# A change to a kernel

A Trainium2 kernel in raw Bass for eight cores. Each change is traced through the code before it is run; then its result is given, and at the end why.

## The inputs

From the reference program:

~~~python
D_MODEL = 1024
BATCH = 4
SEQ = 4096
DEPTH = 2
DEC_BATCH = 128
DEC_SEQ = 8
PAST_LEN = 8192
PAGE_SIZE = 128
N_HEADS = 16
N_KV_HEADS = 2
HEAD_DIM = 64
GROUP = N_HEADS // N_KV_HEADS
ATTN_WIDTH = N_HEADS * HEAD_DIM
KV_WIDTH = N_KV_HEADS * HEAD_DIM
CONV_DIM = D_MODEL
CONV_GROUPS = 16
CONV_WIDTH = 3
WINDOW = 128
BLOCK = 128
N_BUCKETS = 32
MAX_DISTANCE = 128
D_FF = 4 * D_MODEL
N_BRANCH = 2
N_MOD = 6
RMS_EPS = 1e-6
NEG_INF = -1e30
PROJ_COLS = 3 * CONV_DIM + ATTN_WIDTH + 2 * KV_WIDTH + N_BRANCH * D_MODEL
SPLITS = (CONV_DIM, 2 * CONV_DIM, 3 * CONV_DIM, 3 * CONV_DIM + ATTN_WIDTH,
          3 * CONV_DIM + ATTN_WIDTH + KV_WIDTH, 3 * CONV_DIM + ATTN_WIDTH + 2 * KV_WIDTH)
kernel_name = "hybrid_conv_swa_sink_decoder_step"
def setup_inputs(seed: int = 0) -> dict:
    key = jax.random.key(seed)
    ks = jax.random.split(key, 26)
    def nrm(k, shape, scale):
        return jax.random.normal(k, shape, jnp.float32) * scale
    buf = min(WINDOW, PAST_LEN)
    return {
        "x_prompt": nrm(ks[0], (BATCH, SEQ, D_MODEL), 1.0),
        "x_sample": nrm(ks[1], (DEC_BATCH, DEC_SEQ, D_MODEL), 1.0),
        "c_prompt": nrm(ks[2], (BATCH, D_MODEL), 1.0),
        "c_sample": nrm(ks[3], (DEC_BATCH, D_MODEL), 1.0),
        "state_conv": nrm(ks[4], (DEPTH, DEC_BATCH, CONV_WIDTH - 1, CONV_DIM), 1.0),
        "cache_k": nrm(ks[5], (DEPTH, DEC_BATCH, buf, N_KV_HEADS, HEAD_DIM), 1.0),
        "cache_v": nrm(ks[6], (DEPTH, DEC_BATCH, buf, N_KV_HEADS, HEAD_DIM), 1.0),
        "w_ada": nrm(ks[7], (DEPTH, D_MODEL, N_MOD * D_MODEL), 0.3 * D_MODEL ** -0.5),
        "b_ada": nrm(ks[8], (DEPTH, N_MOD * D_MODEL), 0.02),
        "g_pre1": 1.0 + nrm(ks[9], (DEPTH, D_MODEL), 0.05),
        "w_in": nrm(ks[10], (DEPTH, D_MODEL, PROJ_COLS), D_MODEL ** -0.5),
        "conv_w": nrm(ks[11], (DEPTH, CONV_WIDTH, CONV_DIM), CONV_WIDTH ** -0.5),
        "w_br_conv": nrm(ks[12], (DEPTH, CONV_DIM, D_MODEL), CONV_DIM ** -0.5),
        "w_br_attn": nrm(ks[13], (DEPTH, ATTN_WIDTH, D_MODEL), ATTN_WIDTH ** -0.5),
        "w_o": nrm(ks[14], (DEPTH, D_MODEL, D_MODEL), D_MODEL ** -0.5),
        "sinks": nrm(ks[15], (DEPTH, N_HEADS), 0.5),
        "g_post1": 1.0 + nrm(ks[16], (DEPTH, D_MODEL), 0.05),
        "g_pre2": 1.0 + nrm(ks[17], (DEPTH, D_MODEL), 0.05),
        "w_ff1": nrm(ks[18], (DEPTH, D_MODEL, D_FF), D_MODEL ** -0.5),
        "w_ff2": nrm(ks[19], (DEPTH, D_FF, D_MODEL), D_FF ** -0.5),
        "g_post2": 1.0 + nrm(ks[20], (DEPTH, D_MODEL), 0.05),
        "rel_table": nrm(ks[21], (N_BUCKETS, N_HEADS), 0.5),
    }
~~~

## The kernel

This version passes the check below. Parts that the changes do not touch are left out, as marked.

~~~python
import math
from contextlib import ExitStack
import numpy as np
import concourse.bass as bass
import concourse.mybir as mybir
from concourse.bass_utils import run_bass_kernel_spmd
F32 = mybir.dt.float32
BF16 = mybir.dt.bfloat16
AF = mybir.ActivationFunctionType
ALU = mybir.AluOpType
NCORES = 8
D = 1024
NCH = 8
DEPTH = 2
NPB = 18
NSEQ = 16
# ... lines 17 to 64 left out
    def done(self, ins, *keys):
        ins.then_inc(self.sem, self.step)
        self.n += self.step
        for key in keys:
            assert key not in self.at, (self.name, key)
            self.at[key] = self.n
class Engine:
# ... lines 72 to 74 left out
    def wait_ge(self, sig, *key):
        if sig.counted is None:
            return
        v = sig.counted[key]
        if v > self.passed.get(sig.name, 0):
            self.passed[sig.name] = v
            self.e.wait_ge(sig.sem, v)
T = 384
NTILE = 6
NWSLOT = 11
PER_PASS = 69
W_CG, W_KV, W_Q, W_GATE, W_BG, W_BRC, W_BRA, W_WO, W_FF1, W_FF2 = 0, 8, 9, 13, 21, 25, 29, 33, 37, 53
# ... lines 87 to 93 left out
        self.t, self.group, self.side = t, t // 2, t % 2
        self.has_s = t == NTILE - 1
        self.Tp = 256 if self.has_s else 384
        self.slot = 1 + 3 * self.side
    def lo(self, l):
        return 128 if self.t == 0 and l == 1 else 0
# ... lines 100 to 103 left out
TL = [Tile(t) for t in range(NTILE)]
def slice_of(kind, m):
    if kind in ("cg", "xc"):
        return W_CG + m, 0 if kind == "cg" else 1
    if kind in ("k", "v"):
        return W_KV, 0 if kind == "k" else 1
    first = {"q": W_Q, "gate": W_GATE, "bg": W_BG, "brc": W_BRC, "bra": W_BRA, "wo": W_WO, "ff1": W_FF1}[kind]
    return first + m // 2, m % 2
def following(t, l):
    if l + 1 < DEPTH:
        return t, l + 1
    return (t + 2, 0) if t + 2 < NTILE else None
def norm_chain(t, l, which, at):
# ... lines 117 to 119 left out
    for c in range(NCH):
        out.append((at["res"][c], ("res", which, t, l, c)))
        if nxt and c > 1:
            out.append((at["res"][c], ("sq", pre) + nxt + (c - 2,)))
    if nxt:
        out += [(at["res"][7], ("sq", pre) + nxt + (6,)), (at["res"][7], ("sq", pre) + nxt + (7,))]
        out.append((at["pre"], ("rms", pre) + nxt))
        for c in range(NCH):
            out.append((at["nrm"][c], ("nrm", pre) + nxt + (c,)))
# ... lines 129 to 133 left out
def woven(units, extras):
    out, extras = [], list(extras)
    for end, steps in units:
        out += steps
        while extras and extras[0][0] <= end:
            out.append(extras.pop(0)[1])
    return out + [s for _, s in extras]
def dense_block(t, l, kinds, first=0):
    return [(first + i, [("dense", t, l, kind, m)]) for i, (kind, m) in enumerate(kinds)]
def head_block(t, l, kinds, first=0):
    four = tuple(kinds[:4])
    return [(first + 1, [("four", t, l, four, 0)]), (first + 3, [("four", t, l, four, 1)])] + dense_block(t, l, kinds[4:], first + 4)
def pair(t, l, kind, m):
    return [("four", t, l, ((kind, m), (kind, m + 1)), part) for part in range(2)]
def ff2_block(t, l, ms, first=0):
    out = []
    for i, m in enumerate(ms):
# ... lines 151 to 161 stand in the diff
        return [("sc",) + u + (kb,), ("ex",) + u + (kb,), ("pr",) + u + (kb,)]
    events = [score(units[0], 0), score(units[0], 1)]
    for i, u in enumerate(units):
        more = i + 1 < len(units)
        events.append(score(units[i + 1], 0) if more else [])
# ... lines 167 to 173 stand in the diff
        out.append(s)
        out += late
        late = []
        done += w
        while i < len(events) and done * len(events) >= (i + 0.5) * total:
            out += events[i][:-1]
# ... lines 180 to 182 left out
def make_plan():
    plan = [("sq", "pre1", 0, 0, c) for c in range(NCH)] + [("rms", "pre1", 0, 0)]
    plan += [("mod", 0, "sc1"), ("mod", 0, "sh1")]
# ... lines 186 to 188 left out
    cgxc = [(kind, m) for m in range(NCH) for kind in ("cg", "xc")]
    ff1 = [("ff1", m) for m in range(32)]
    for group in range(NTILE // 2):
        for l in range(DEPTH):
            a, b = 2 * group, 2 * group + 1
            def mods(n):
                return [("mod",) + MODS[l, n]] if group == 0 and (l, n) in MODS else []
            last = (group - 1, 1) if l == 0 else (group, 0)
            for t in (a, b):
                p = head_block(t, l, [("q", m) for m in range(6)])
# ... lines 199 to 205 stand in the diff
                if t == a:
                    extras = first_b if last[0] < 0 else norm_chain(2 * last[0] + 1, last[1], "post2", AT_GATE)
# ... lines 208 to 216 stand in the diff
                p += dense_block(t, l, [("bra", m) for m in range(NCH)], 4)
                wo = [(13, pair(t, l, "wo", 0))]
                for m in range(2, NCH):
                    wo.append((12 + m, [("dense", t, l, "wo", m)] + ([("stat", "post1", t, l, m - 2)])))
                wo[-1][1].append(("stat", "post1", t, l, 6))
                plan += woven(p + wo, norm_chain(a, l, "post1", AT_WO) if t == b else [])
            plan += mods(4)
            for t in (a, b):
                plan += woven(head_block(t, l, ff1[:20]), norm_chain(b, l, "post1", AT_FF1) if t == a else [])
            plan += mods(5)
            for t in (a, b):
                plan += woven(dense_block(t, l, ff1[20:]) + ff2_block(t, l, range(2), 12), [])
            plan += mods(6)
            for t in (a, b):
                plan += woven(ff2_block(t, l, range(2, 4)), [])
            plan += mods(7)
            for t in (a, b):
                plan += woven(ff2_block(t, l, range(4, 8)), norm_chain(a, l, "post2", AT_FF2) if t == b else [])
            plan += mods(8)
    b = NTILE - 1
    end = {"rms": 0, "res": (0,) * 8}
    return plan + [s for _, s in norm_chain(b, DEPTH - 1, "post2", end)]
PLAN = make_plan()
def weight_order():
    out, seen = [], set()
    def use(key):
        if key not in seen:
            seen.add(key)
            out.append(key)
    for s in PLAN:
        if s[0] == "mod":
            for i in range(4):
                use(("mod", s[1], s[2], i))
        elif s[0] == "dense":
            use(("pass", TL[s[1]].group, s[2], slice_of(s[3], s[4])[0]))
        elif s[0] == "four":
            for kind, m in s[3]:
                use(("pass", TL[s[1]].group, s[2], slice_of(kind, m)[0]))
# ... lines 255 to 260 stand in the diff
    def din(name, shape):
        return nc.dram_tensor(name, list(shape), F32, kind="ExternalInput").ap()
    def dout(name, shape):
        return nc.dram_tensor(name, list(shape), F32, kind="ExternalOutput").ap()
    xin = din("xin", [NTILE, 128, NCH, T])
    xh_d = din("xh", [128, NCH, 128])
# ... lines 267 to 280 left out
    yout = dout("yout", [NTILE, 128, NCH, T])
# ... lines 282 to 288 left out
    def sb(name, shape, dt):
        return es.enter_context(nc.sbuf_tensor(name, list(shape), dt))
    signals = {}
    def signal(name, step=1):
        s = Signal(es.enter_context(nc.semaphore(name)), name, step, None if counts is None else counts[name])
        signals[name] = s
        return s
    xT = [sb("xT%d" % s, [128, NCH, T], F32) for s in range(2)]
    hu = [sb("hu%d" % s, [128, NCH * T + NCH * (T + 2)], BF16) for s in range(2)]
    big = [sb("big%d" % s, [128, 32, T], BF16) for s in range(2)]
    sqr2 = sb("sqr2", [128, 4, T], BF16)
    sqr = [sqr2[:, 2 * s:2 * s + 2, :] for s in range(2)]
    tmpc = sqr2[:].rearrange("p a t -> p (a t)").bitcast(F32).rearrange("p (u t) -> p u t", u=2)
    rstd = [sb("rstd%d" % s, [128, T], F32) for s in range(2)]
    hb = [h[:, 0:NCH * T].rearrange("p (c t) -> p c t", c=NCH) for h in hu]
    u_p = [h[:, NCH * T:NCH * T + NCH * (T + 2)].rearrange("p (c t) -> p c t", c=NCH) for h in hu]
    mixed = [h[:, 0:2 * NCH * T].bitcast(F32).rearrange("p (c t) -> p c t", c=NCH) for h in hu]
    att = sb("att", [128, 5120], F32)
# ... lines 307 to 309 left out
    xpre = [att[:, 0:NCH * T].rearrange("p (c t) -> p c t", c=NCH),
            big[0][:, 8:24, :].rearrange("p c t -> p (c t)").bitcast(F32).rearrange("p (c t) -> p c t", c=NCH)]
    tmpn = att[:, 3072:4608].rearrange("p (u t) -> p u t", u=4)
    kvout = [None, att[:, 4608:4864], att[:, 4864:5120]]
    bdmf = att[:, 0:128]
    identf = att[:, 128:256]
# ... lines 316 to 321 left out
    bflat = big[1].rearrange("p c t -> p (c t)")
    xh = bflat[:, 3072:5120].bitcast(F32).rearrange("p (c t) -> p c t", c=NCH)
    hh = bflat[:, 5120:6144].rearrange("p (c t) -> p c t", c=NCH)
    sqh = bflat[:, 6144:7168].rearrange("p (c t) -> p c t", c=NCH)
    rstdh = bflat[:, 7168:7424].bitcast(F32)
    cgh = bflat[:, 7424:7456].bitcast(F32).rearrange("p (c t) -> p c t", c=NCH)
    tmph = bflat[:, 7680:9728].bitcast(F32).rearrange("p (c t) -> p c t", c=NCH)
# ... lines 329 to 335 stand in the diff
    pack = sb("pack", [128, 361], F32)
    vecsT, cinT, es_t, hmask = pack[:, 0:208], pack[:, 208:344], pack[:, 344:360], pack[:, 360:361]
    u_s = sb("u_s", [128, NCH, NSEQ, 10], BF16)
    ustl = sb("ustl", [128, NCH, 32], F32)
    utail = sb("utail", [128, NCH, 2], F32)
    ucarry = sb("ucarry", [128, DEPTH, NCH, 2], BF16)
# ... lines 342 to 348 stand in the diff
    pall = es.enter_context(nc.psum_tensor("pall", [128, 4096], F32))
    BANK_D, BANK_O = 6, 7
    def bank(i):
        return pall[:, i * 512:(i + 1) * 512]
    ps_full = signal("ps_full")
# ... lines 354 to 359 stand in the diff
    xh_here, pack_here, setup_here = signal("xh_here", 16), signal("pack_here", 16), signal("setup_here", 16)
    ck_here, cv_here, sc_here = signal("ck_here", 16), signal("cv_here", 16), signal("sc_here", 16)
    y_out = [[signal("y_out%d%d" % (s, h), 16) for h in range(4)] for s in range(2)]
    kv_out, cache_out, convp_out, convs_out = signal("kv_out", 16), signal("cache_out", 16), signal("convp_out", 16), signal("convs_out", 16)
    def wsource(key):
        if key[0] == "mod":
            return w_ada[key[1], PARTS[key[2]][1] // 2 + key[3]]
        _, _, l, i = key
        if i < W_BRC:
            return w_in[l, i]
        if i < W_BRA:
            return w_brc[l, i - W_BRC]
        if i < W_WO:
            return w_bra[l, i - W_BRA]
        if i < W_FF1:
            return w_o[l, i - W_WO]
        if i < W_FF2:
            return w_ff1[l, i - W_FF1]
        return w_ff2[l, i - W_FF2]
    def wview(k, kch):
        return wslot[:, k % NWSLOT, :].rearrange("p (c e) -> p c e", c=kch)
    def row(gofs, l):
        return l * 104 + gofs
    def lo_of(which, t, l):
        return 0 if which == "pre1" else TL[t].lo(l)
    def x_of(which, t, l):
        return xpre[TL[t].side] if which == "pre1" and l == 0 and t >= 2 else xT[TL[t].side]
    def wait_x(eng, which, t, l, c):
        if which == "pre1" and l == 0:
            if t >= 2:
                eng.wait_ge(xpre_here[TL[t].side][c // 4], t)
            else:
                eng.wait_ge(x_here[TL[t].side][c // 4], t)
# ... lines 393 to 396 left out
    def square_of(which, t, m):
        s = TL[t].side
        if which == "post1":
            return big[s][:, 16 + m, :]
        if which == "pre2":
            return big[s][:, 24 + m, :]
        if which == "pre1":
            return big[s][:, m, :]
        return sqr[s][:, m % 2, :]
    AFFINE = {"pre1": (0, 1), "pre2": (3, 4)}
    GAIN = {"wo": (2, "ga1", "post1"), "ff2": (5, "ga2", "post2")}
# ... lines 408 to 413 stand in the diff
    last_unit = {key: [u for u in att_units if (u[0] // 2, u[1]) == key][-1] for key in first_unit}
    def tensor_program(pe):
        emptied = {}
        ring = {"dense": 0}
        held = {"attention": False}
        def next_bank():
            ring["dense"] += 1
            return 2 + ring["dense"] % 4 if held["attention"] else ring["dense"] % 6
        def claim(b):
            if b in emptied:
                pe.wait_ge(emptied[b][0], *emptied[b][1])
        def mm(out, lhsT, rhs, start, stop, **kw):
            return pe.e.matmul(out, lhsT=lhsT, rhs=rhs, start=start, stop=stop, **kw)
        def slice_here(k):
            pe.wait_ge(w_here[k % NWSLOT], k)
        def h_ready(which, t, l, c):
            pe.wait_ge(v_norm, "hb", which, t, l, c)
        def operand(kind, t, l, c, lo):
            s = TL[t].side
            if kind == "brc":
                pe.wait_ge(v_evac, "conv", t, l, c)
                return big[s][:, 16 + c, lo:T]
            if kind == "bra":
                pe.wait_ge(v_att, "fo", t, l, len(TL[t].units(l)) - 1)
                return big[s][:, 24 + c, lo:T]
            if kind == "wo":
                pe.wait_ge(v_evac, "merge", t, l, c)
                return big[s][:, c, lo:T]
            h_ready("pre2" if kind == "ff1" else "pre1", t, l, c)
            return hb[s][:, c, lo:T]
        def freed(kind, t, l, m):
            if kind == "xc":
                return (v_u, ("u", t, l, m))
            if kind in ("brc", "bra"):
                return (v_evac, (kind, t, l, m))
            if kind in ("wo", "ff2") and TL[t].has_s:
                return (v_evac, (kind, t, l, m))
# ... lines 451 to 453 left out
        def dense(t, l, kind, m):
# ... lines 455 to 467 left out
        def four(t, l, tiles, part):
            g = TL[t]
            if part == 0:
                held["four"] = [next_bank() for _ in tiles]
# ... lines 472 to 474 left out
                for (kind, m), b in zip(tiles, held["four"]):
# ... lines 476 to 484 left out
        def ff2(t, l, m, half):
# ... lines 486 to 529 left out
        def halo_norm():
            claim(BANK_O)
            for c in range(NCH):
                pe.wait_ge(a_sq, "h")
                ins = mm(bank(BANK_O)[:, 0:128], ones_m[:], sqh[:, c, :], c == 0, c == NCH - 1)
            ps_full.done(ins, ("h_stats",))
            emptied[BANK_O] = (a_norm, ("h_ln",))
        def halo_u():
            b = next_bank()
            claim(b)
            pe.wait_ge(a_norm, "hh")
            for part in range(2):
                for m in range(NCH):
                    k = WINDEX["pass", 0, 0, W_CG + m]
                    slice_here(k)
                    for c in range(NCH):
                        o = (part * NCH + m) * 2
                        ins = mm(bank(b)[:, o:o + 2], wview(k, 8)[:, c, part * 128:(part + 1) * 128], hh[:, c, 126:128], c == 0, c == NCH - 1)
            ps_full.done(ins, ("h_u",))
            bank_of["h_u"] = b
            emptied[b] = (v_u, ("h_u",))
        def halo_kv():
            b = next_bank()
            claim(b)
            k = WINDEX["pass", 0, 0, W_KV]
            wv = wview(k, 8)
            for c in range(NCH):
                mm(bank(b)[:, 0:128], wv[:, c, 0:128], hh[:, c, :], c == 0, c == NCH - 1)
            for c in range(NCH):
                ins = mm(bank(b)[:, 128:256], hh[:, c, :], wv[:, c, 128:256], c == 0, c == NCH - 1)
            ps_full.done(ins, ("h_kv",))
            bank_of["h_kv"] = b
            emptied[b] = (v_evac, ("h_v",))
        def stat(which, t, l, m):
            b = BANK_D + TL[t].side
            lo = lo_of(which, t, l)
            if m == 0:
                claim(b)
            pe.wait_ge(a_sq, which, t, l, m)
            ins = mm(bank(b)[:, lo:T], ones_m[:], square_of(which, t, m)[:, lo:T], m == 0, m == NCH - 1)
# ... lines 570 to 591 stand in the diff
            qv = big[g.side][:, 24 + 4 * quad:28 + 4 * quad, j * 128:(j + 1) * 128]
            if first_unit[g.group, l] == (t, l, n):
                held["attention"] = True
            claim(0)
            claim(1)
            pe.wait_ge(a_evac, "q", t, l, 4 * quad + 3)
            pe.wait_ge(a_evac, "k", t, l, 0)
            if g.side == 0 and j == 0 and g.group > 0:
                pe.wait_ge(v_u, "kvcopy", g.group - 1, l)
            if g.is_s(j) and kb == 0:
                pe.wait_ge(ck_here, l)
                for sq in range(NSEQ):
                    for gq in range(2):
                        p0, p1 = gq * 64, (gq + 1) * 64
                        ins = mm(bank(gq)[:, sq * 32:(sq + 1) * 32], kcT[p0:p1, sq, :], qv[p0:p1, :, sq * 8:sq * 8 + 8], True, True, skip_group_check=True)
            else:
                for gq in range(2):
                    p0, p1 = gq * 64, (gq + 1) * 64
                    ins = mm(bank(gq), kT[p0:p1, l, g.slot + j - 1 + kb, :], qv[p0:p1], True, True)
            ps_full.done(ins, ("sc", t, l, n, kb))
            emptied[0] = emptied[1] = (a_att, ("ex", t, l, n, kb))
        def weigh(t, l, n):
# ... lines 614 to 616 left out
            claim(BANK_D)
            for kb in range(2):
                pe.wait_ge(v_att, "pr", t, l, n, kb)
                for gq in range(2):
                    ins = mm(bank(BANK_D)[gq * 64:(gq + 1) * 64, :], ones64[:], pt[:, kb, gq], kb == 0, kb == 1)
            ps_full.done(ins, ("D", t, l, n))
            emptied[BANK_D] = (v_att, ("fd", t, l, n))
            claim(BANK_O)
            pe.wait_ge(v_evac, "v", t, l)
            if g.is_s(j):
                pe.wait_ge(cv_here, l)
                for gq in range(2):
                    mm(bank(BANK_O)[gq * 64:(gq + 1) * 64, :], vtm[:, l, 6, gq * 64:(gq + 1) * 64], pt[:, 1, gq], True, False, skip_group_check=True)
                po = bank(BANK_O).rearrange("p (c q) -> p c q", c=4)
# ... lines 631 to 641 left out
        def mod(l, part):
            b = next_bank()
            claim(b)
            pe.wait_ge(a_set, "scT")
            for i in range(4):
                k = WINDEX["mod", l, part, i]
                slice_here(k)
                wv = wview(k, 8)
                for mt in range(2):
                    m = 2 * i + mt
                    for c in range(NCH):
                        ins = mm(bank(b)[:, m * 17:(m + 1) * 17], wv[:, c, mt * 128:(mt + 1) * 128], scT[:, c, :], c == 0, c == NCH - 1)
                ps_full.done(ins, ("w", k), *([("mod", l, part)] if i == 3 else []))
            bank_of["mod", l, part] = b
            emptied[b] = (v_set, ("mod", l, part))
        pe.wait_ge(v_set, "rell")
        for kb in range(2):
            for b in range(4):
                pv = bank(4 * kb + b).rearrange("p (h i) -> p h i", i=32)
                for i in range(32):
                    o = (127, 255)[kb] - (32 * b + i)
                    lw = frevb0[:, o:o + 128] if o % 2 == 0 else frevb1[:, o - 1:o - 1 + 128]
                    mm(pv[:, :, i], lw, relh, True, False)
                    ins = mm(pv[:, :, i], lw, rell, False, True)
                ps_full.done(ins, ("E", kb, b))
                emptied[4 * kb + b] = (a_set, ("Etab", kb, b))
        pe.wait_ge(v_set, "ones")
        for s in PLAN:
            if s[0] == "dense":
                dense(*s[1:])
            elif s[0] == "four":
                four(*s[1:])
            elif s[0] == "ff2":
                ff2(*s[1:])
            elif s[0] == "v":
                v_tokens(*s[1:])
            elif s[0] == "kvout":
                kv_tokens(*s[1:])
            elif s[0] == "stat":
                stat(*s[1:])
# ... lines 682 to 689 stand in the diff
                weigh(*s[1:])
            elif s[0] == "mod":
                mod(*s[1:])
            elif s[0] == "h_norm":
                halo_norm()
            elif s[0] == "h_u":
# ... lines 696 to 698 left out
    def scalar_program(act):
# ... lines 700 to 707 left out
        def rms(which, t, l):
            s, lo = TL[t].side, lo_of(which, t, l)
            act.wait_ge(ps_full, "stats", which, t, l)
# ... lines 711 to 713 left out
            a_norm.done(e.activation(out=rstd[s][:, lo:T], in_=bank(BANK_D + s)[:, lo:T], func=AF.Ln, bias=epsc[:, 0:1]), ("ln", which, t, l))
            act.wait_ge(a_norm, "ln", which, t, l)
            a_norm.done(e.activation(out=rstd[s][:, lo:T], in_=rstd[s][:, lo:T], func=AF.Exp, scale=-0.5), ("rstd", which, t, l))
        def scaled(t, l, kind, m):
            g, lo = TL[t], TL[t].lo(l)
            kg, part, which = GAIN[kind]
            pv = bank(bank_of[kind, t, l, m])
            act.wait_ge(ps_full, kind, t, l, m)
            act.wait_ge(v_set, "der", l, part)
            a_sq.done(e.activation(out=square_of(which, t, m)[:, lo:T], in_=pv[:, lo:T], func=AF.Square), (which, t, l, m))
            a_evac.done(e.activation(out=mixed[g.side][:, m, lo:g.Tp], in_=pv[:, lo:g.Tp], func=AF.Identity, scale=der[:, l, kg, m, 0:1]), (kind, t, l, m))
        def evac(t, l, kind, m):
            g, lo, s = TL[t], TL[t].lo(l), TL[t].side
            if kind in ("xc", "brc", "bra"):
# ... lines 728 to 730 left out
            act.wait_ge(ps_full, kind, t, l, m)
            pv = bank(bank_of[kind, t, l, m])
            if kind == "cg":
                if m % 2 in tmpc_user:
                    act.wait_ge(v_u, "u", *tmpc_user[m % 2])
                tmpc_user[m % 2] = (t, l, m)
                ins = copy(tmpc[:, m % 2, :], pv[:, 0:T])
            elif kind == "k":
                if g.side == 1 and g.group > 0:
                    act.wait_ge(v_u, "kvcopy", g.group - 1, l)
# ... lines 741 to 752 left out
        def kv_block(l, j):
            act.wait_ge(ps_full, "kvout", l, j)
# ... lines 755 to 757 left out
        def exps(t, l, n, kb):
# ... lines 759 to 761 left out
            act.wait_ge(ps_full, "sc", t, l, n, kb)
# ... lines 763 to 769 left out
        def halo_norm():
            act.wait_ge(xh_here, "xh")
            a_sq.done(e.activation(out=sqh, in_=xh, func=AF.Square), ("h",))
            act.wait_ge(ps_full, "h_stats")
# ... lines 774 to 777 left out
            act.wait_ge(v_set, "der", 0, "sh1")
# ... lines 779 to 781 left out
        act.wait_ge(pack_here, "pack")
        a_set.done(e.activation(out=scT[:].rearrange("p c n -> p (c n)"), in_=cinT, func=AF.Silu), ("scT",))
        a_set.done(e.activation(out=es_t, in_=es_t, func=AF.Exp), ("es",))
        for kb in range(2):
            for b in range(4):
                act.wait_ge(ps_full, "E", kb, b)
                a_set.done(e.activation(out=Etab[:, kb, :, 32 * b:32 * b + 32], in_=bank(4 * kb + b).rearrange("p (h i) -> p h i", i=32), func=AF.Exp), ("Etab", kb, b))
        act.wait_ge(v_set, "eps")
        for s in PLAN:
# ... lines 791 to 809 left out
            elif s[0] == "h_u":
                act.wait_ge(ps_full, "h_u")
                a_evac.done(copy(cgh, bank(bank_of["h_u"])[:, 0:16].rearrange("p (c t) -> p c t", t=2)), ("h_cg",))
            elif s[0] == "h_kv":
                act.wait_ge(ps_full, "h_kv")
                a_evac.done(copy(kT[:, 0, 0, :], bank(bank_of["h_kv"])[:, 0:128]), ("h_k",))
    def vector_program(dve):
        e = dve.e
        tmpn_user, pt_user, held = {}, {}, {"ff1": None}
        def tt(out, a, b, op):
            return e.tensor_tensor(out=out, in0=a, in1=b, op=op)
        def cp(out, in_):
            return e.tensor_copy(out=out, in_=in_)
        def ts(out, in0, s, op):
            return e.tensor_scalar(out=out, in0=in0, scalar1=s, scalar2=None, op0=op)
# ... lines 825 to 828 left out
        def normed(which, t, l, c, i):
# ... lines 830 to 839 left out
            dve.wait_ge(v_set, "der", l, PART_OF[ka])
            dve.wait_ge(v_set, "der", l, PART_OF[kb])
# ... lines 842 to 844 left out
            if g.has_s:
                sv = seqs(tv[:, g.Tp:T])
                dve.wait_ge(v_norm, "t", which, t, l, c)
                dve.wait_ge(v_set, "der", l, PART_OF[ka])
                v_norm.done(tt(sv, sv, by_seq(l, ka, c), ALU.mult), ("ts", which, t, l, c))
                dve.wait_ge(v_norm, "ts", which, t, l, c)
                dve.wait_ge(v_set, "der", l, PART_OF[kb])
                v_norm.done(tt(seqs(hb[1][:, c, g.Tp:T]), sv, by_seq(l, kb, c), ALU.add), ("hb", which, t, l, c))
        def residual(which, t, l, c):
# ... lines 854 to 858 left out
            if g.has_s:
                dve.wait_ge(v_evac, kind, t, l, c)
            if which == "post1" and l == 0:
                dve.wait_ge(x_here[g.side][c // 4], t)
# ... lines 863 to 865 left out
        def scaled_sample(l, kind, m):
            t = NTILE - 1
            kg, part, _ = GAIN[kind]
            dve.wait_ge(a_evac, kind, t, l, m)
            v_evac.done(tt(seqs(mixed[1][:, m, 256:T]), seqs(bank(bank_of[kind, t, l, m])[:, 256:T]), by_seq(l, kg, m), ALU.mult), (kind, t, l, m))
        def gated(t, l, m):
            g = TL[t]
            dve.wait_ge(ps_full, "xc", t, l, m)
            dve.wait_ge(a_evac, "cg", t, l, m)
            pv, cg = bank(bank_of["xc", t, l, m]), tmpc[:, m % 2, :]
            if not g.has_s:
                v_u.done(tt(u_p[g.side][:, m, 2:2 + T], pv[:, 0:T], cg, ALU.mult), ("u", t, l, m))
                return
            Tp = g.Tp
            if m == 0:
                dve.wait_ge(sc_here, l)
                v_u.done(cp(u_s[:, :, :, 0:2], ustl[:].rearrange("p c (s r) -> p c s r", r=2)), ("us", l))
                if l > 0:
                    dve.wait_ge(convp_out, l - 1)
            v_u.done(tt(u_p[g.side][:, m, 2:2 + Tp], pv[:, 0:Tp], cg[:, 0:Tp], ALU.mult))
            v_u.done(tt(utail[:, m, :], pv[:, Tp - 2:Tp], cg[:, Tp - 2:Tp], ALU.mult))
            v_u.done(tt(u_s[:, m, :, 2:10], seqs(pv[:, Tp:T]), seqs(cg[:, Tp:T]), ALU.mult))
            dve.wait_ge(v_u, "us", l)
            v_u.done(tt(ustl[:, m, :].rearrange("p (s r) -> p s r", r=2), seqs(pv[:, Tp:T])[:, :, 6:8], seqs(cg[:, Tp:T])[:, :, 6:8], ALU.mult), ("u", t, l, m))
        def evac(t, l, kind, m):
            g, lo, s = TL[t], TL[t].lo(l), TL[t].side
            if kind == "xc":
                gated(t, l, m)
            elif kind == "brc":
                dve.wait_ge(ps_full, "brc", t, l, m)
                dve.wait_ge(a_evac, "gate", t, l, m)
                v_evac.done(tt(big[s][:, m, lo:T], bank(bank_of["brc", t, l, m])[:, lo:T], big[s][:, m, lo:T], ALU.mult), ("brc", t, l, m))
            elif kind == "bra":
                dve.wait_ge(ps_full, "bra", t, l, m)
                dve.wait_ge(a_evac, "gate", t, l, 8 + m)
                v_evac.done(tt(big[s][:, 8 + m, lo:T], bank(bank_of["bra", t, l, m])[:, lo:T], big[s][:, 8 + m, lo:T], ALU.mult), ("bra", t, l, m))
                dve.wait_ge(v_evac, "bra", t, l, m)
                v_evac.done(tt(big[s][:, m, lo:T], big[s][:, m, lo:T], big[s][:, 8 + m, lo:T], ALU.add), ("merge", t, l, m))
            elif kind == "wo" and g.has_s:
                scaled_sample(l, "wo", m)
            elif kind == "ff1":
                if held["ff1"]:
                    squared(*held["ff1"])
                held["ff1"] = (t, l, m)
        def squared(t, l, m):
            s, lo = TL[t].side, TL[t].lo(l)
            dve.wait_ge(a_evac, "ff1", t, l, m)
# ... lines 913 to 929 stand in the diff
            v_u.done(cp(ucarry[:, l], u_p[g.side][:, :, T:T + 2]), ("carry", t, l))
        def values(t, l):
            g = TL[t]
            dve.wait_ge(ps_full, "v", t, l)
            v_evac.done(cp(vtm[:, l, g.slot:g.slot + 3, :].rearrange("p a b -> p (a b)"), bank(bank_of["v", t, l])[:, 0:T]), ("v", t, l))
        def probs(t, l, n, kb):
# ... lines 936 to 938 left out
            if u in pt_user and pt_user[u] != (t, l, n):
                dve.wait_ge(ps_full, "O", *pt_user[u])
# ... lines 941 to 946 left out
            if g.is_s(j) and kb == 0:
                for gq in range(2):
                    ins = tt(out[:, gq].rearrange("p c (s i) -> p s c i", i=8), ev[:, gq * 512:(gq + 1) * 512].rearrange("p (s c i) -> p s c i", c=4, i=8),
                             tab[:, gq, :, 0:8].unsqueeze(1).to_broadcast([128, 16, 4, 8]), ALU.mult)
# ... lines 951 to 953 left out
            ins = tt(out, ev.rearrange("p (g c q) -> p g c q", g=2, c=4), tab, ALU.mult)
            v_att.done(ins, ("raw",) + name if masked else name)
            if masked:
                dve.wait_ge(v_att, "raw", *name)
                flat = out.rearrange("p g c q -> p (g c) q")
                if g.is_s(j):
                    v_att.done(tt(flat, flat, bdm[:].unsqueeze(1).to_broadcast([128, 8, 128]), ALU.mult), name)
                else:
                    v_att.done(ts(flat, flat, hmask, ALU.mult), name)
        def denominator(t, l, n):
            j, quad = TL[t].units(l)[n]
            dve.wait_ge(ps_full, "D", t, l, n)
            dve.wait_ge(a_set, "es")
            if TL[t].group == 2:
                dve.wait_ge(kv_out, l, 2)
            v_att.done(tt(rD[:, unit_index[t, l, n] % 2], bank(BANK_D).rearrange("p (c q) -> p c q", c=4),
                          es_t[:, l * 8 + 4 * quad:l * 8 + 4 * quad + 4].unsqueeze(2).to_broadcast([128, 4, 128]), ALU.add), ("fd", t, l, n))
        def attended(t, l, n):
            j, quad = TL[t].units(l)[n]
            dve.wait_ge(ps_full, "O", t, l, n)
# ... lines 974 to 990 stand in the diff
            dve.wait_ge(v_evac, "v", 2 * group + 1, l)
            dve.wait_ge(a_evac, "k", 2 * group + 1, l, 0)
            v_u.done(cp(vtm[:, l, 0, :], vtm[:, l, 6, :]))
            v_u.done(cp(kT[:, l, 0, :], kT[:, l, 6, :]), ("kvcopy", group, l))
        def mod(l, part):
            k, r, gofs, form = PARTS[part]
            dst = der[:, l, k]
            dve.wait_ge(ps_full, "mod", l, part)
            dve.wait_ge(pack_here, "pack")
            name = ("der", l, part)
            v_set.done(tt(dst, bank(bank_of["mod", l, part])[:, 0:NCH * 17].rearrange("p (m n) -> p m n", n=17),
                          vecsT[:, row(56, l) + r:row(56, l) + r + 8].unsqueeze(2).to_broadcast([128, NCH, 17]), ALU.add),
                       ("mod", l, part), *([name] if form == "b" else []))
            if form == "b":
                return
            gvec = vecsT[:, row(gofs, l):row(gofs, l) + 8].unsqueeze(2).to_broadcast([128, NCH, 17])
            dve.wait_ge(v_set, "mod", l, part)
            if form == "a":
                v_set.done(ts(dst, dst, 1.0, ALU.add), ("one", l, part))
                dve.wait_ge(v_set, "one", l, part)
            v_set.done(tt(dst, dst, gvec, ALU.mult), name)
        v_set.done(e.memset(epsc[:], EPS), ("eps",))
        v_set.done(e.memset(ones_m[:], 1.0 / 1024.0))
        v_set.done(e.memset(ones64[:], 1.0), ("ones",))
        v_set.done(e.memset(ucarry[:], 0.0), ("ucarry",))
        dve.wait_ge(setup_here, "setup")
        v_set.done(cp(relh, relx), ("relh",))
        v_set.done(cp(frevb0, frev[:, 0:382]))
# ... lines 1019 to 1025 stand in the diff
            if s[0] == "dense":
                evac(*s[1:])
            elif s[0] == "four" and s[4] == 1:
                for kind, m in s[3]:
                    evac(s[1], s[2], kind, m)
            elif s[0] == "ff2":
# ... lines 1032 to 1034 left out
                if s[4] == 1 and TL[s[1]].has_s:
                    scaled_sample(s[2], "ff2", s[3])
            elif s[0] == "v":
                values(*s[1:])
            elif s[0] == "res":
                residual(*s[1:])
            elif s[0] == "nrm":
                normed(*s[1:], i_norm)
# ... lines 1043 to 1048 stand in the diff
                probs(*s[1:])
            elif s[0] == "fd":
# ... lines 1051 to 1058 stand in the diff
                mod(*s[1:])
            elif s[0] == "h_norm":
                dve.wait_ge(xh_here, "xh")
                dve.wait_ge(a_norm, "h_rstd")
                v_norm.done(tt(tmph, xh, rstdh.unsqueeze(1).to_broadcast([128, NCH, 128]), ALU.mult), ("h_t",))
            elif s[0] == "h_u":
                dve.wait_ge(a_evac, "h_cg")
                v_u.done(tt(ucarry[:, 0], bank(bank_of["h_u"])[:, 16:32].rearrange("p (c t) -> p c t", t=2), cgh, ALU.mult), ("h_u",))
                dve.wait_ge(v_u, "h_u")
            elif s[0] == "h_kv":
                dve.wait_ge(a_evac, "h_k")
# ... lines 1070 to 1085 stand in the diff
            cs = slice(4 * half, 4 * half + 4)
            sig.done(e.dma_start(out=buf[:, cs, :], in_=xin[t, :, cs, :]), (t,))
        setup_here.done(e.dma_start(out=att[:, 0:655], in_=setup), ("setup",))
        pack_here.done(e.dma_start(out=pack[:], in_=lasting), ("pack",))
        for half in range(2):
            load(x_here[0][half], xT[0], 0, half)
        sp.wait_ge(w_here[7], 7)
        xh_here.done(e.dma_start(out=xh, in_=xh_d), ("xh",))
        for half in range(2):
            load(x_here[1][half], xT[1], 1, half)
        sc_here.done(e.dma_start(out=ustl[:].rearrange("p c t -> p (c t)"), in_=sconv[0]), (0,))
        for s in PLAN:
# ... lines 1098 to 1102 left out
            elif s[0] == "nrm" and s[1] == "pre1" and s[3] == 0 and s[2] >= 2 and s[4] == 7:
                t = s[2]
                for half in range(2):
                    for q in (2 * half, 2 * half + 1):
                        sp.wait_ge(y_out[TL[t].side][q], t - 2)
                    load(x_here[TL[t].side][half], xT[TL[t].side], t, half)
            elif s[0] == "res" and s[1] == "post2" and s[3] == 1 and s[4] % 2 == 1:
                t, c = s[2], s[4]
                sp.wait_ge(v_norm, "x", "post2", t, 1, c)
                y_out[TL[t].side][c // 2].done(e.dma_start(out=yout[t, :, c - 1:c + 1, :], in_=xT[TL[t].side][:, c - 1:c + 1, :]), (t,))
            elif s[0] == "ff2" and s[2] == 1 and s[3:] == (7, 1) and TL[s[1]].side == 0 and s[1] + 3 < NTILE:
                sp.wait_ge(ps_full, "ff2", s[1], 1, 7)
                for half in range(2):
                    load(xpre_here[1][half], xpre[1], s[1] + 3, half)
            elif s[0] == "kvout":
                l, j = s[1], s[2]
                sp.wait_ge(a_evac, "kvout", l, j)
                kv_out.done(e.dma_start(out=kvp[l] if j == 1 else kvsn[l], in_=kvout[j]), (l, j))
            elif s[0] == "carry" and s[1] == NTILE - 1:
                l = s[2]
                sp.wait_ge(v_u, "u", NTILE - 1, l, 7)
# ... lines 1124 to 1136 left out
        for s in range(2):
            for q in range(4):
                sp.wait_ge(y_out[s][q], NTILE - 2 + s)
    with es:
        with nc.Block() as block:
            @block.tensor
            def _(e):
                tensor_program(Engine(e))
            @block.scalar
            def _(e):
                scalar_program(Engine(e))
            @block.vector
            def _(e):
                vector_program(Engine(e))
            @block.gpsimd
            def _(e):
                gpsimd_program(Engine(e))
            @block.sync
            def _(e):
# ... lines 1156 to 1163 left out
def _prep(x_prompt, x_sample, c_prompt, c_sample, state_conv, cache_k, cache_v,
# ... lines 1165 to 1199 left out
    vecsT = np.ascontiguousarray(vecs.T)
# ... lines 1201 to 1207 left out
    for core in range(NCORES):
# ... lines 1209 to 1246 left out
    for core in range(NCORES):
# ... lines 1248 to 1270 left out
~~~

## The check

Each version is built for the chip and then run in the instruction-level simulator with its race detector on. The run must end, and the outputs must be finite and agree with the reference within bounds. A version can fail by a data race, a semaphore race, a deadlock, NaN or inf, wrong values, a read of memory that it has not written, or a refusal by the build. The simulator fills memory that was never written with NaN and refuses most reads of bytes that still belong to an earlier tile.

## Change 1, to the kernel above

~~~diff
--- before.py
+++ after.py
@@ -151,11 +151,27 @@
         out.append((first + 4 * i + 1, [("ff2", t, l, m, 0)] + ([("stat", "post2", t, l, m - 1)] if m else [])))
         out.append((first + 4 * i + 3, [("ff2", t, l, m, 1)]))
     return out
-def conv_block(t, l):
-    out = [("dense", t, l, "bg", 0)]
-    for m in range(1, NCH):
-        out += [("dense", t, l, "bg", m), ("conv", t, l, m - 1)]
-    return out + [("conv", t, l, 7)] + pair(t, l, "brc", 0) + [("dense", t, l, "brc", m) for m in range(2, NCH)]
+def conv_work(a, b, l, mods):
+    gates = [(t, m) for t in (a, b) for m in range(NCH)]
+    out, waiting = [("head", b, l)], []
+    def b_g():
+        t, m = gates.pop(0)
+        out.extend([("taps", t, l, m), ("dense", t, l, "bg", m)])
+        waiting.append(("conv", t, l, m))
+        if len(waiting) > 1:
+            out.append(waiting.pop(0))
+    for m in range(NCH):
+        out += [("dense", b, l, "cg", m), ("dense", b, l, "xc", m)]
+        for _ in range((1, 1, 2, 1, 2, 1, 1, 2)[m]):
+            b_g()
+    out += [("carry", b, l)] + mods
+    for m in range(NCH):
+        if gates:
+            b_g()
+        elif waiting:
+            out.append(waiting.pop(0))
+        out.append(("dense", a, l, "brc", m))
+    return out + pair(b, l, "brc", 0) + [("dense", b, l, "brc", m) for m in range(2, NCH)]
 def attention_events(a, b, l):
     units = [(t, l, n) for t in (a, b) for n in range(len(TL[t].units(l)))]
     def score(u, kb):
@@ -167,7 +183,7 @@
         events.append([("wd",) + u] + (score(units[i + 1], 1)[:1] if more else []) + [("fd",) + u] + (score(units[i + 1], 1)[1:] if more else []) + [("fo",) + u])
     return events
 def with_attention(work, events):
-    cost = [{"conv": 3, "mod": 10, "carry": 0}.get(s[0], 8) for s in work]
+    cost = [{"conv": 0, "taps": 0, "mod": 10, "carry": 0, "head": 0}.get(s[0], 8) for s in work]
     out, done, total, late = [], 0, sum(cost), []
     i = 0
     for s, w in zip(work, cost):
@@ -199,7 +215,7 @@
                 kv = [("dense", t, l, "k", 0), ("v", t, l)]
                 if TL[t].has_s:
                     kv += [("kvout", l, 1), ("kvout", l, 2)]
-                p += [(7, kv + ([("diag", group, l)] if t == b else []))] + dense_block(t, l, [("gate", m) for m in range(12)], 8)
+                p += [(7, kv)] + dense_block(t, l, [("gate", m) for m in range(12)], 8)
                 if t == 0 and l == 0:
                     p.append((19, [("h_kv",)]))
                 extras = []
@@ -208,9 +224,8 @@
                 plan += woven(p, extras)
             plan += mods(1)
             plan += [("dense", a, l, "q", m) for m in (6, 7)]
-            work = [("dense", a, l) + s for s in cgxc] + ([("h_u",)] if a == 0 and l == 0 else []) + [("carry", a, l)]
-            work += [("dense", b, l, "q", m) for m in (6, 7)] + [("dense", b, l) + s for s in cgxc] + [("carry", b, l)]
-            work += mods(2) + conv_block(a, l) + conv_block(b, l) + mods(3)
+            work = [("dense", a, l) + s for s in cgxc] + ([("h_u",)] if a == 0 and l == 0 else []) + [("head", a, l), ("carry", a, l)]
+            work += [("dense", b, l, "q", m) for m in (6, 7)] + conv_work(a, b, l, mods(2)) + mods(3)
             plan += with_attention(work, attention_events(a, b, l)) + [("kvcopy", group, l)]
             for t in (a, b):
                 p = dense_block(t, l, [("gate", m) for m in range(12, 16)])
@@ -255,6 +270,20 @@
         elif s[0] == "ff2":
             use(("pass", TL[s[1]].group, s[2], W_FF2 + 2 * s[3] + s[4]))
     return out
+def used_up(s):
+    if s[0] == "mod":
+        return [("mod", s[1], s[2], i) for i in range(4)]
+    if s[0] == "kvout":
+        return [("pass", NTILE // 2 - 1, s[1], W_KV)] if s[2] == 2 else []
+    if s[0] not in ("dense", "four", "ff2", "v") or TL[s[1]].side == 0:
+        return []
+    head = ("pass", TL[s[1]].group, s[2])
+    if s[0] == "v":
+        return [] if TL[s[1]].has_s else [head + (W_KV,)]
+    if s[0] == "ff2":
+        return [head + (W_FF2 + 2 * s[3] + s[4],)]
+    tiles = [s[3:]] if s[0] == "dense" else s[3] if s[4] == 1 else []
+    return [head + (slice_of(kind, m)[0],) for kind, m in tiles if kind not in ("k", "v") and slice_of(kind, m)[1] == 1]
 WORDER = weight_order()
 WINDEX = {key: k for k, key in enumerate(WORDER)}
 def emit(nc, counts):
@@ -329,7 +358,8 @@
     kT = sb("kT", [128, DEPTH, 7, 128], BF16)
     vtm = sb("vtm", [128, DEPTH, 7, 128], BF16)
     Etab = sb("Etab", [128, 2, 16, 128], BF16)
-    diag = sb("diag", [128, 24, 128], BF16)
+    cvout = sb("cvout", [128, 3, T], F32)
+    cvtmp = sb("cvtmp", [128, T], F32)
     der = sb("der", [128, DEPTH, 6, NCH, 17], F32)
     kcT = sb("kcT", [128, NSEQ, 128], BF16)
     vc = sb("vc", [128, NSEQ, 128], BF16)
@@ -342,7 +372,6 @@
     scT = sb("scT", [128, NCH, 17], BF16)
     ones_m = sb("ones_m", [128, 128], BF16)
     ones64 = sb("ones64", [128, 64], BF16)
-    identb = sb("identb", [128, 128], BF16)
     bdm = sb("bdm", [128, 128], BF16)
     epsc = sb("epsc", [128, 1], F32)
     wslot = sb("wslot", [128, NWSLOT, 8 * WCOLS], BF16)
@@ -354,6 +383,7 @@
     a_evac, a_sq, a_norm, a_att, a_set = signal("a_evac"), signal("a_sq"), signal("a_norm"), signal("a_att"), signal("a_set")
     v_evac, v_norm, v_u = signal("v_evac"), signal("v_norm"), signal("v_u")
     v_att, v_mlp, v_set = signal("v_att"), signal("v_mlp"), signal("v_set")
+    p_conv = signal("p_conv")
     w_here = [signal("w_here%d" % i, 16) for i in range(NWSLOT)]
     x_here = [[signal("x_here%d%d" % (s, h), 16) for h in range(2)] for s in range(2)]
     xpre_here = [[signal("xpre_here%d%d" % (s, h), 16) for h in range(2)] for s in range(2)]
@@ -408,6 +438,8 @@
     PART_OF = {0: "sc1", 1: "sh1", 3: "sc2", 4: "sh2"}
     bank_of = {}
     att_units = [s[1:] for s in PLAN if s[0] == "wd"]
+    taps_at = [s[1:] for s in PLAN if s[0] == "taps"]
+    taps_index = {s[1:]: i for i, s in enumerate([s for s in PLAN if s[0] == "taps"])}
     unit_index = {u: i for i, u in enumerate(att_units)}
     first_unit = {(t // 2, l): n for t, l, n in reversed(att_units)}
     first_unit = {key: [u for u in att_units if (u[0] // 2, u[1]) == key][0] for key in first_unit}
@@ -570,22 +602,6 @@
             if m == NCH - 1:
                 ps_full.done(ins, ("stats", which, t, l))
                 emptied[b] = (a_norm, ("ln", which, t, l))
-        def conv(t, l, m):
-            g = TL[t]
-            lo, Tp = g.lo(l), g.Tp
-            b = next_bank()
-            claim(b)
-            pe.wait_ge(v_u, "u", t, l, m)
-            pe.wait_ge(v_u, "carry", t, l)
-            pe.wait_ge(v_set, "diag", g.group, l)
-            for j in range(3):
-                ins = mm(bank(b)[:, lo:Tp], diag[:, j * 8 + m, :], u_p[g.side][:, m, lo + j:j + Tp], j == 0, j == 2)
-            if g.has_s:
-                for j in range(3):
-                    ins = mm(bank(b)[:, Tp:T].rearrange("p (s i) -> p s i", i=8), diag[:, j * 8 + m, :], u_s[:, m, :, j:j + 8], j == 0, j == 2)
-            ps_full.done(ins, ("conv", t, l, m))
-            bank_of["conv", t, l, m] = b
-            emptied[b] = (v_evac, ("conv", t, l, m))
         def scores(t, l, n, kb):
             g = TL[t]
             j, quad = g.units(l)[n]
@@ -682,8 +698,6 @@
             elif s[0] == "rms" and s[1] in ("pre1", "pre2"):
                 for m in range(NCH):
                     stat(*s[1:], m)
-            elif s[0] == "conv":
-                conv(*s[1:])
             elif s[0] == "sc":
                 scores(*s[1:])
             elif s[0] == "wd":
@@ -913,17 +927,18 @@
             v_mlp.done(tt(big[s][:, m, lo:T], big[s][:, m, lo:T], big[s][:, m, lo:T], ALU.mult), (t, l, m))
         def convolved(t, l, m):
             s, lo = TL[t].side, TL[t].lo(l)
-            dve.wait_ge(ps_full, "conv", t, l, m)
+            dve.wait_ge(p_conv, "conv", t, l, m)
             dve.wait_ge(a_evac, "bg", t, l, m)
-            v_evac.done(tt(big[s][:, 16 + m, lo:T], bank(bank_of["conv", t, l, m])[:, lo:T], big[s][:, 16 + m, lo:T], ALU.mult), ("conv", t, l, m))
+            v_evac.done(tt(big[s][:, 16 + m, lo:T], cvout[:, taps_index[t, l, m] % 3, lo:T], big[s][:, 16 + m, lo:T], ALU.mult), ("conv", t, l, m))
+        def head(t, l):
+            if t > 0:
+                dve.wait_ge(v_u, "carry", t - 1, l)
+            v_u.done(cp(u_p[TL[t].side][:, :, 0:2], ucarry[:, l]), ("head", t, l))
         def carry(t, l):
             g = TL[t]
             dve.wait_ge(v_u, "u", t, l, 7)
-            ins = cp(u_p[g.side][:, :, 0:2], ucarry[:, l])
             if g.has_s:
-                v_u.done(ins, ("carry", t, l))
                 return
-            v_u.done(ins, ("head", t, l))
             if t == 0:
                 v_u.done(ts(u_p[0][:, :, 128:130], u_p[0][:, :, 128:130], hmask, ALU.mult))
             dve.wait_ge(v_u, "head", t, l)
@@ -974,17 +989,6 @@
             dve.wait_ge(a_att, "rD", t, l, n)
             v_att.done(tt(big[TL[t].side][:, 24 + 4 * quad:28 + 4 * quad, j * 128:(j + 1) * 128], bank(BANK_O).rearrange("p (c q) -> p c q", c=4),
                           rD[:, unit_index[t, l, n] % 2], ALU.mult), ("fo", t, l, n))
-        def diagonals(group, l):
-            if (group, l) != (0, 0):
-                last = (2 * group + 1, 0) if l else (2 * group - 1, 1)
-                dve.wait_ge(ps_full, "conv", *last, 7)
-            dve.wait_ge(v_set, "identb")
-            dve.wait_ge(pack_here, "pack")
-            for j in range(3):
-                for c in range(NCH):
-                    col = row(32, l) + j * 8 + c
-                    ins = ts(diag[:, j * 8 + c, :], identb[:], vecsT[:, col:col + 1], ALU.mult)
-            v_set.done(ins, ("diag", group, l))
         def kv_copy(group, l):
             if group == 2:
                 return
@@ -1019,7 +1023,6 @@
         v_set.done(cp(frevb1, frev[:, 1:383]))
         dve.wait_ge(v_set, "relh")
         v_set.done(tt(rell, relx, relh, ALU.subtract), ("rell",))
-        v_set.done(cp(identb[:], identf), ("identb",))
         v_set.done(cp(bdm[:], bdmf), ("bdm",))
         i_norm = 0
         for s in PLAN:
@@ -1043,6 +1046,8 @@
                 i_norm += 1
             elif s[0] == "conv":
                 convolved(*s[1:])
+            elif s[0] == "head":
+                head(*s[1:])
             elif s[0] == "carry":
                 carry(*s[1:])
             elif s[0] == "pr":
@@ -1051,8 +1056,6 @@
                 denominator(*s[1:])
             elif s[0] == "fo":
                 attended(*s[1:])
-            elif s[0] == "diag":
-                diagonals(*s[1:])
             elif s[0] == "kvcopy":
                 kv_copy(*s[1:])
             elif s[0] == "mod":
@@ -1070,16 +1073,53 @@
                 v_evac.done(cp(vtm[:, 0, 0, :], bank(bank_of["h_kv"])[:, 128:256]), ("h_v",))
     def gpsimd_program(pool):
         e = pool.e
-        for k, key in enumerate(WORDER):
+        issued = {"n": 0}
+        cv_user = {}
+        def next_slice():
+            k = issued["n"]
+            issued["n"] += 1
             if k >= NWSLOT:
                 pool.wait_ge(ps_full, "w", k - NWSLOT)
-            w_here[k % NWSLOT].done(e.dma_start(out=wslot[:, k % NWSLOT, :], in_=wsource(key)), (k,))
+            w_here[k % NWSLOT].done(e.dma_start(out=wslot[:, k % NWSLOT, :], in_=wsource(WORDER[k])), (k,))
             for l in range(DEPTH):
-                if key == (("pass", 0, 0, W_FF1), ("pass", 2, 0, W_FF1 - 1))[l]:
+                if WORDER[k] == (("pass", 0, 0, W_FF1), ("pass", 2, 0, W_FF1 - 1))[l]:
                     if l > 0:
                         pool.wait_ge(ps_full, "O", NTILE - 1, l - 1, 5)
                     ck_here.done(e.dma_start(out=kcT[:].rearrange("p s t -> p (s t)"), in_=ckT[l]), (l,))
                     cv_here.done(e.dma_start(out=vc[:].rearrange("p s t -> p (s t)"), in_=cvk[l]), (l,))
+        def taps(t, l, m):
+            g, lo = TL[t], TL[t].lo(l)
+            i = taps_index[t, l, m]
+            cvt = cvout[:, i % 3, :]
+            w = [vecsT[:, row(32 + 8 * j, l) + m:row(32 + 8 * j, l) + m + 1] for j in range(3)]
+            pool.wait_ge(pack_here, "pack")
+            pool.wait_ge(v_u, "u", t, l, m)
+            pool.wait_ge(v_u, "head" if g.side else "carry", t, l)
+            if i % 3 in cv_user:
+                pool.wait_ge(v_evac, "conv", *cv_user[i % 3])
+            cv_user[i % 3] = (t, l, m)
+            parts = [(cvt[:, lo:g.Tp], [u_p[g.side][:, m, lo + j:j + g.Tp] for j in range(3)], "p")]
+            if g.has_s:
+                parts.append((cvt[:, g.Tp:T].rearrange("p (s i) -> p s i", i=8), [u_s[:, m, :, j:j + 8] for j in range(3)], "s"))
+            for out, u, which in parts:
+                tmp = cvtmp[:, g.Tp:T].rearrange("p (s i) -> p s i", i=8) if which == "s" else cvtmp[:, lo:g.Tp]
+                p_conv.done(e.tensor_scalar(out=out, in0=u[0], scalar1=w[0], scalar2=None, op0=ALU.mult), (which, "a", t, l, m))
+                for j in (1, 2):
+                    if j == 2 or i > 0:
+                        pool.wait_ge(p_conv, *((which, 1, t, l, m) if j == 2 else ("conv",) + taps_at[i - 1]))
+                    p_conv.done(e.tensor_scalar(out=tmp, in0=u[j], scalar1=w[j], scalar2=None, op0=ALU.mult), (which, "b%d" % j, t, l, m))
+                    pool.wait_ge(p_conv, which, "b%d" % j, t, l, m)
+                    p_conv.done(e.tensor_tensor(out=out, in0=out, in1=tmp, op=ALU.add), (which, j, t, l, m), *([("conv", t, l, m)] if j == 2 and (which == "s" or not g.has_s) else []))
+        freed = set()
+        for _ in range(NWSLOT):
+            next_slice()
+        for s in PLAN:
+            if s[0] == "taps":
+                taps(*s[1:])
+            freed.update(used_up(s))
+            while issued["n"] < len(WORDER) and WORDER[issued["n"] - NWSLOT] in freed:
+                next_slice()
+        assert issued["n"] == len(WORDER)
     def sync_program(sp):
         e = sp.e
         def load(sig, buf, t, half):
~~~

### Trace

1. Hunks in order.
   - `conv_work` replaces `conv_block`: B-gate tiles and `taps`/`conv` steps are interleaved with b's `cg`/`xc`.
   - `with_attention` costs change; the `diag` step goes; a `head` step is added.
   - `used_up` maps a plan step to the weight slices it finishes.
   - SBUF: `diag` and `identb` go; `cvout` [128,3,384] and `cvtmp` [128,384] in fp32 come. Semaphore `p_conv` is new, as are `taps_at` and `taps_index`.
   - PE `conv` goes, with its bank and its waits on `u`, `carry` and `diag`.
   - DVE: `convolved` reads `cvout`; `head` is split from `carry`; `diagonals` goes.
   - GpSimd: weight loads now follow `PLAN`, mixed with `taps`.

2. Space. `diag` held 24·128·2 = 6144 B and `identb` 256 B. `cvout` takes 4608 B and `cvtmp` 1536 B, 6144 B together. Use falls by 256 B per partition.

3. Plan order inside `conv_work`. The counts (1,1,2,1,2,1,1,2) sum to 11: the first loop does a's eight gates and b's 0..2. The second loop does b's 3..7 for m=0..4, and m=5 pops `conv b 7`. After each `b_g`, one conv stays in `waiting`. `conv a 7` is popped after `taps b 0`, inside the first loop, so all a convs precede `brc a 0`. All b convs precede `pair(b, l, "brc", 0)`. The PE wait `v_evac, "conv"` therefore always names earlier plan steps.

4. Can the weight ring deadlock, since GpSimd now blocks on `taps` before later loads? Number q3 as 0. Then cg0..7 are 1..8, bg0..3 are 9..12. Load 11 (bg2) needs q3 released: b's q 7 did it before the interleave. Load 12 (bg3) needs cg0, released by b's `xc 0`; bg3's first use is a's gate 6, at b's m=4. With mods(2) as 13..16, cg1..4 are needed, all released by then. brc0..3 are 17..20 and need cg5, cg6, cg7 and bg0; bg0 is finished by b's gate 1, in the first loop. Without mods, brc0..3 are 13..16 and need cg2..5. Every needed load is emitted before its user.

5. Does `used_up` release too early or never? Dense and four tiles release on side 1 with second half; `W_KV` on b's `v`, or on `kvout` 2 for the last tile. `h_u` and `h_kv` come in tile 0's part or before b's `cg`, so they read earlier than the release. The load still waits `ps_full, "w", k - NWSLOT`, so even the plan-time release is only a position. The lines that post some "w" keys are left out; they are unaltered. The end assertion holds, as every slice reaches a last user.

6. The second sample-cache load sits at wo3 of group 2, and WORDER eleven earlier is brc2. It is issued after b's brc 5 in the plan and waits for O of (5,0,5), possibly a later plan step. What PE needs until then is brc3 for b's 6 and 7, already loaded, and no `taps` stand before that O. GpSimd stalls briefly, no cycle.

7. Attention placement with the cheaper work. Work is about 128 + 16 + 128 + 128 + 128 = 528; b's q 7 ends at 144 (152 with `h_u`, whose total is larger). With 12 units there are 26 events; b's first score is event 12, at 12.5/26·528 ≈ 253. For t=0, l=1 with 10 units it is event 8 of 22, about 204. Both lie behind b's q, so `a_evac, "q"` is satisfiable.

8. `head`/`carry`. For t=0, l=0 `ucarry` was written by `h_u`, which DVE waits on; for t>0 `head` waits `carry` of t-1. That wait is needed now, since b's head precedes b's products. For b of group 2, `carry` posts nothing, and `taps` asks for "head" on side 1, so no missing key. `carry` waits "head" before overwriting `ucarry`, which closes the write after read. For t=0 the `hmask` multiply comes before the "carry" increment, so a's taps, which wait "carry", see it.

9. Is b's early head a write over live `mixed[1]`, which shares `hu`? Its readers are residuals on DVE for the previous layer, several waited DVE steps earlier; b's q tiles already needed the norms made after them. Closed.

10. `taps` chain, i=0: "a" writes `cvt`; b1 writes `cvtmp`; wait b1; add; wait add 1; b2; wait b2; add 2 with key "conv". For i=1, "a" uses slot 1; b1 waits conv of taps 0, which had read `cvtmp`. For i=3, slot 0 waits `v_evac, "conv"` of taps 0, whose conv stands in the plan after taps 1. A middle trip such as i=50 is alike. For the last tile, "s" uses columns 256..383, waiting on the previous taps too, and "conv" is posted only on the "s" add. Each in-place add waits for b1 or b2, whose count includes "a".

11. Could the next "a" raise `p_conv` and meet DVE's wait for the previous conv? The Trainium skill's GPSIMD page says a core starts the next instruction after its own share, while completion needs all eight cores. Each core serves instructions in order, so the later one cannot complete first. Counts arrive in order. The same page's warning about reads across cores does not bite: all operands keep their partitions, and waits stand anyway.

12. Operands. All are SBUF, none PSUM; reads are bf16 at odd columns (a multiple of 2 bytes), and scalars are fp32 [128,1] in `vecsT`. The tap index `row(32 + 8 * j, l) + m` equals the old `row(32, l) + j * 8 + c`. `pack_here` is waited. Column 0..1 of `u_p` come from `head`, `lo+j:j+Tp` reaches column 385 of 386.

13. Write after read on `u_p` and `u_s`. PE used to read them; now GpSimd does. DVE's `convolved` waits `p_conv` for each, before it writes the next layer's `u`, `head` or `us`. ACT's `mixed` writes follow `wo`, which waits on merges behind every conv. Closed transitively.

14. Removed waits. `diagonals` waited for `pack_here` on DVE; `mod` does that earlier. `bdm` lacks its own wait, yet later `v_set` "der" counts cover it. ACT's write of a's `bg` into `big[0]` 16.., where `xpre[1]` lies, comes after b's `cg 0`, which needs every chunk of b's hb.

15. Weighing: the riskiest new access is the GpSimd reading and rewriting of `cvout`/`cvtmp` beside DVE, closed by `pool.wait_ge(v_evac, "conv", *cv_user[i % 3])` and the `p_conv` chain. The ring of eleven slots closes by step 4. No fault was found; what remains is unseen lines, so a pass is expected.

Verdict before the run: it passes the check (chance of passing: 81 in 100).

### Result

The version passed the check. It also gave the right result on a Trainium2 chip.

## Why change 1 passed

A near version failed with a data race:

~~~text
RaceCondition: Single-core race (core 0)
READ(ucarry) without proper synchronization with prior op WRITE(ucarry) which is DVE instruction #744, but this READ is only synchronized with DVE instructions through #743.
Prior Instruction I-24512 : DVE TensorCopy out=[dt.bfloat16@ucarry_set:[[32, 128], [1, 16]]] in=[dt.bfloat16@hu0_set+3456:[[6160, 128], [386, 8], [1, 2]]]  update:S[v_u]++1
Current Instruction I-24515 : DVE TensorCopy out=[dt.bfloat16@hu1_set+3072:[[6160, 128], [386, 8], [1, 2]]] in=[dt.bfloat16@ucarry_set:[[32, 128], [1, 16]]]  update:S[v_u]++1
~~~

From that version to this one:

~~~diff
--- before.py
+++ after.py
@@ -932,4 +932,6 @@
             v_evac.done(tt(big[s][:, 16 + m, lo:T], cvout[:, taps_index[t, l, m] % 3, lo:T], big[s][:, 16 + m, lo:T], ALU.mult), ("conv", t, l, m))
         def head(t, l):
+            if t > 0:
+                dve.wait_ge(v_u, "carry", t - 1, l)
             v_u.done(cp(u_p[TL[t].side][:, :, 0:2], ucarry[:, l]), ("head", t, l))
         def carry(t, l):
~~~

The place where the near version broke is the two-column hand-over through `ucarry`. Before the change, `carry` for b waited `dve.wait_ge(v_u, "u", t, l, 7)` and only then read `ucarry`. That count on `v_u` comes after a's carry, so it covered the write. The change moves this read into `head`, placed by `[("head", b, l)]` ahead of all of b's products, so the old wait no longer protects it.

The new line is `dve.wait_ge(v_u, "carry", t - 1, l)`. The near version lacks exactly that wait and its guard. Its message shows DVE copying `hu0_set+3456` (3072 + 384, the tail columns of a's `u_p`) into `ucarry`, then DVE copying `ucarry` to `hu1_set+3072`, synchronized only through #743 while the write is #744. Offset 0 of `ucarry` means layer 0; the group is not printed.

The rule comes from the message and from the Trainium skill's VectorE page: neither queue order nor the DRAIN makes a same-engine read-after-write safe without a semaphore.

In the other direction, `dve.wait_ge(v_u, "head", t, l)` precedes the rewrite of `ucarry`. The new Pool chain is held by the `p_conv` waits and by `pool.wait_ge(v_evac, "conv", *cv_user[i % 3])`.

The trace in hindsight. Step 8 decided it: it saw that `head` for b now stands before b's products and that its wait is "needed now". Step 15 ranked the `cvout`/`cvtmp` chain as riskiest instead; the near version broke at `ucarry`.

Step 4 is false in "Without mods, brc0..3 are 13..16 and need cg2..5": 13 to 16 minus 11 gives 2 to 5, which are cg1..4. They are released by then, so its conclusion stands.

Steps 5 and 7 leaned on left-out lines (the "w" postings, the unit lists). The pass settles the open doubts about the weight ring, the second sample-cache load of step 6 and the Pool chain for the simulator run; the result also reports a right run on the chip.

To carry over. When a read is moved earlier on the same VectorE queue, check which wait used to cover its producer's write, and whether a wait on that write still stands before the read's new place.
